# Two-layer transformer trunk with rotary, dilated and differential attention, and gating

A Trainium2 kernel in Tile, and a series of changes to it. Each change is traced through the code, then its result is given.

Weights stream from HBM on the sync queue into three `raw` slots, and the scalar and vector engines split each into a rounded part and a remainder, four `wh` and `wl` slots deep. The main loop walks the first 624 of 640 weight slots, and `last_chunk` walks the rest. In the loop, TensorE accumulates each chunk over 16 contraction tiles in PSUM, and `evac_v`, `evac_rope`, `evac_z` or `evac_o` empties the chunk. `at(slot, f)` places norm factors, attention stages and transposes at fixed slots between the matmuls. Layer 0 uses dilated softmax attention for groups 0 and 1 and differential attention for groups 2 and 3; layer 1 is causal, and the last chunk also applies the final norm. The framework derives all waits from the tiles that each instruction reads and writes, and hands out slots per tag.

## The inputs

The reference program's inputs, by name, type and shape:

~~~text
x: float32 [1, 256, 2048]
norm_ab: float32 [1, 2048]
w_in_ab: float32 [1, 2048, 8192]
w_out_ab: float32 [1, 2048, 2048]
lam_ab: float32 [1, 4, 128]
subln_ab: float32 [1, 256]
norm_c: float32 [1, 2048]
w_in_c: float32 [1, 2048, 8192]
w_out_c: float32 [1, 2048, 2048]
final_norm: float32 [2048]
~~~

## The kernel

This version passes the check below.

~~~python
import math
from contextlib import ExitStack
import concourse.bass as bass
import concourse.tile as tile
from concourse import mybir
from concourse._compat import with_exitstack
F32 = mybir.dt.float32
F32R = mybir.dt.float32r
AF = mybir.ActivationFunctionType
ALU = mybir.AluOpType
AX = mybir.AxisListType
PSUM = bass.MemoryType.PSUM
P = 128
S = 256
D = 2048
KT = D // P
CW = 512
HD = 128
EPS = 1e-6
SCALE = HD ** -0.5
LAM_INIT = 0.8 - 0.6 * math.exp(-0.3 * 0)
AHEAD = 3
WARM = 10
RAW_BUFS = 3
SPLIT_BUFS = 4
def layer_chunks():
    c = []
    for g in range(4):
        qkz = [(kind, g, j, CW // 2) for kind in "qkz" for j in range(2)]
        v = [("v", g, 0, CW)]
        c += v + qkz if g == 0 else qkz + v
    return c + [("o", n, 0, CW) for n in range(4)]
def columns(layer, kind, g, j):
    if kind == "o":
        return g * CW
    if layer == 1:
        base = {"q": 0, "k": 4, "v": 8, "z": 12}[kind]
    elif g < 2:
        base = {"q": 0, "k": 2, "v": 4, "z": 12}[kind]
    else:
        base = {"q": 4, "k": 6, "v": 8, "z": 12}[kind]
    return (base + g) * CW + j * CW // 2
@with_exitstack
def trunk(ctx, tc, x_nat, x_t, w0, o0, w1, o1, g0, g1, gfin, lam, subln, cos_t, sin_t,
          mask_d, mask_c, ident_in, out):
    nc = tc.nc
    const = ctx.enter_context(tc.tile_pool(name="const", bufs=1))
    wpool = ctx.enter_context(tc.tile_pool(name="wpool", bufs=SPLIT_BUFS))
    work = ctx.enter_context(tc.tile_pool(name="work", bufs=1))
    pacc = ctx.enter_context(tc.tile_pool(name="pacc", bufs=2, space=PSUM))
    patt = ctx.enter_context(tc.tile_pool(name="patt", bufs=1, space=PSUM))
    chunks = [(kind, layer, g, j, w) for layer in range(2) for kind, g, j, w in layer_chunks()]
    starts, total = [], 0
    for c in chunks:
        starts.append(total)
        total += c[4] * KT // CW
    wide = {}
    for c, t in zip(chunks, starts):
        for n in range(t // 4, (t + c[4] * KT // CW) // 4):
            wide[n] = c[4]
    n_in = 16 * KT // 4
    n_layer = 20 * KT // 4
    NR = total // 4
    raws, splits = {}, {}
    def source(n):
        layer, i = divmod(n, n_layer)
        return (w0, w1)[layer][i] if i < n_in else (o0, o1)[layer][i - n_in]
    def load(n):
        if n >= NR or n in raws:
            return
        t = wpool.tile([P, 4 * CW], F32, tag="raw", name=f"raw{n}", bufs=RAW_BUFS)
        if n == 0:
            for i in range(3):
                if i != 1:
                    load_x(i)
                nc.sync.dma_start(t[:, (0, 1, 2)[i] * CW:(1, 2, 4)[i] * CW],
                                  source(0)[:, (0, 1, 2)[i] * CW:(1, 2, 4)[i] * CW])
        elif n < 4:
            for a in (0, 2):
                load_x(4 * n + a)
                nc.sync.dma_start(t[:, a * CW:(a + 2) * CW], source(n)[:, a * CW:(a + 2) * CW])
        else:
            nc.sync.dma_start(t, source(n))
        raws[n] = t
        for f in after_load.get(n, ()):
            f()
    def split(m):
        if m >= 2 * NR:
            return
        load(m // 2)
        r = raws[m // 2][:, 2 * (m % 2) * CW:2 * (m % 2 + 1) * CW]
        last = m - 2 * NR + 8
        if 0 <= last < 4:
            h = [xhl[2 * last + i].rearrange("p a b -> p (a b)") for i in range(2)]
            lo = [xhl[8 + 2 * last + i].rearrange("p a b -> p (a b)") for i in range(2)]
        else:
            ht = wpool.tile([P, 2 * CW], F32R, tag="wh", name=f"wh{m}")
            lt = wpool.tile([P, 2 * CW], F32R, tag="wl", name=f"wl{m}")
            w = wide[m // 2]
            h, lo = ([t[:, i:i + w] for i in range(0, 2 * CW, w)] for t in (ht, lt))
        if m < 2 or 0 <= last < 4:
            for i in range(2):
                if m == 0:
                    split_x(0, i, xr(i))
                rr = r[:, i * CW:(i + 1) * CW]
                nc.scalar.activation(h[i], rr, AF.Copy)
                nc.vector.tensor_sub(lo[i], rr, h[i].bitcast(F32))
        else:
            nc.scalar.activation(ht, r, AF.Copy)
            nc.vector.tensor_sub(lt, r, ht.bitcast(F32))
        splits[m] = (h, lo)
    g_sb = const.tile([P, 2, KT], F32, name="g_sb")
    ones = const.tile([P, P], F32, name="ones")
    half = const.tile([P, 1], F32, name="half")
    nc.vector.memset(ones, 1.0)
    nc.vector.memset(half, -0.5)
    warm = work.tile([P, 1], F32, tag="warm", name="warm")
    nc.scalar.activation(warm, half, AF.Tanh)
    xraw = [work.tile([P, 4, S], F32, tag=f"yt{i}", name=f"xraw{i}") for i in range(KT // 4)]
    pw = patt.tile([P, P], F32, tag="O", name="pw")
    for i in range(WARM):
        nc.tensor.matmul(pw, ones, ones, start=True, stop=True)
    def load_x(kt):
        nc.sync.dma_start(xraw[kt // 4][:, kt % 4:kt % 4 + 2], x_t[:, kt:kt + 2])
        if kt == 0:
            nc.sync.dma_start(g_sb[:, 0], g0)
    def xr(kt):
        return xraw[kt // 4][:, kt % 4]
    xhl = [const.tile([P, 2, S], F32R, name=f"x{i}") for i in range(KT)]
    x_ins = []
    def split_x(layer, kt, src):
        g = g_sb[:, layer, kt:kt + 1]
        h, lo = xhl[kt][:, 0], xhl[kt][:, 1]
        x_ins.append(nc.scalar.activation(h, src, AF.Copy, scale=g).ins)
        nc.vector.scalar_tensor_tensor(lo, src, g, h.bitcast(F32), op0=ALU.mult, op1=ALU.subtract)
    x_sb = const.tile([P, 2, D], F32, name="x_sb")
    cosT = const.tile([P, S], F32, name="cosT")
    sinT = const.tile([P, S], F32, name="sinT")
    md = const.tile([P, 3 * P], F32, name="md")
    mc = const.tile([P, 3 * P], F32, name="mc")
    ident = const.tile([P, P], F32, name="ident")
    sub_bc = const.tile([P, S], F32, name="sub_bc")
    lam_bc = work.tile([P, 4, HD], F32, tag="yb", name="lam_bc")
    def ld(dst, src):
        return lambda: nc.sync.dma_start(dst, src)
    after_load = {
        6: [ld(cosT, cos_t), ld(sinT, sin_t), ld(ident, ident_in)],
        9: [ld(md, mask_d), ld(lam_bc.rearrange("p a b -> p (a b)"), lam.to_broadcast([P, 4 * HD]))],
        20: [ld(mc, mask_c), ld(sub_bc, subln.to_broadcast([P, S]))],
        24: [ld(g_sb[:, 1], g1), ld(x_sb, x_nat)],
    }
    for m in range(AHEAD):
        split(m)
        if m:
            split_x(0, 2 * m, xr(2 * m))
            split_x(0, 2 * m + 1, xr(2 * m + 1))
    nlam = const.tile([P, 1], F32, name="nlam")
    cr = const.tile([P, S], F32, name="cr")
    sr = const.tile([P, S], F32, name="sr")
    rbc = const.tile([P, S], F32, name="rbc")
    rn = const.tile([P, 2], F32, name="rn")
    ssq = const.tile([P, 2, 4], F32, name="ssq")
    def rsqrt_mean(dst, sums, n):
        v = work.tile([P, 2], F32, tag="v2", name="v2", bufs=2)
        nc.vector.tensor_scalar(v, sums, 1.0 / n, EPS, op0=ALU.mult, op1=ALU.add)
        nc.gpsimd.tensor_tensor(dst, v, half.to_broadcast([P, 2]), op=ALU.pow)
    def first_r_a():
        with tc.issue_after(x_ins[-1]):
            for t in xraw:
                nc.scalar.activation(t, t, AF.Square)
        for i in (0, 2):
            nc.vector.tensor_add(xraw[i], xraw[i], xraw[i + 1])
        nc.vector.tensor_add(xraw[0], xraw[0], xraw[2])
        nc.vector.tensor_add(xraw[0][:, 0:2], xraw[0][:, 0:2], xraw[0][:, 2:4])
        nc.vector.tensor_add(xraw[0][:, 0], xraw[0][:, 0], xraw[0][:, 1])
    def first_r_b():
        pr = patt.tile([P, 2], F32, tag="O", name="pr0")
        for tt in range(2):
            nc.tensor.matmul(pr[:, tt:tt + 1], xraw[0][:, 0, tt * P:(tt + 1) * P], ones[:, 0:1],
                             start=True, stop=True)
        rsqrt_mean(rn, pr, D)
    def rope_tables():
        nc.vector.tensor_mul(cr, cosT, rbc)
        nc.vector.tensor_mul(sr, sinT, rbc)
    def next_sums():
        s = work.tile([P, 2], F32, tag="s2", name="s2")
        nc.vector.tensor_reduce(s, ssq, axis=AX.X, op=ALU.add)
        rsqrt_mean(rn, s, D)
    def r_tables_a():
        dg = work.tile([P, 2, P], F32, tag="t2", name="dg")
        for tt in range(2):
            nc.vector.tensor_scalar(dg[:, tt], ident, rn[:, tt:tt + 1], None, op0=ALU.mult)
        return dg
    def r_tables_b(dg):
        pr = patt.tile([P, S], F32, tag="O", name="pr")
        nc.tensor.matmul(pr, ones, dg.rearrange("p a b -> p (a b)"), start=True, stop=True)
        nc.vector.tensor_copy(rbc, pr)
        rope_tables()
    def lam_calc():
        pd = work.tile([P, HD], F32, tag="t1", name="lamp")
        sm = work.tile([P, 2], F32, tag="lams", name="lams")
        for i in range(2):
            nc.vector.tensor_tensor_reduce(out=pd, in0=lam_bc[:, 2 * i], in1=lam_bc[:, 2 * i + 1],
                                           scale=1.0, scalar=0.0, op0=ALU.mult, op1=ALU.add,
                                           accum_out=sm[:, i:i + 1])
        e = work.tile([P, 2], F32, tag="lame", name="lame")
        nc.scalar.activation(e, sm, AF.Exp)
        nc.vector.tensor_sub(nlam, e[:, 1:2], e[:, 0:1])
        nc.vector.tensor_scalar(nlam, nlam, -LAM_INIT, None, op0=ALU.add)
    fill = {}
    def at(slot, f, *a):
        fill.setdefault(slot, []).append((f, a))
    yh, yl = [], []
    U, Q, K, V = {}, {}, {}, {}
    def evac_z(ps, layer, g, b):
        if b == 0:
            U[layer, g] = work.tile([P, 4, S], F32, tag="u", name="u")
        u = U[layer, g]
        t = work.tile([P, 2, S], F32, tag="t1", name="zt")
        th = work.tile([P, 2, S], F32, tag="t2", name="zth")
        nc.scalar.activation(th, ps[:, :, S:2 * S], AF.Copy)
        nc.vector.tensor_add(t, ps[:, :, 0:S], th)
        nc.vector.tensor_mul(t, t, rbc[:, None, :].to_broadcast([P, 2, S]))
        nc.scalar.activation(th, t, AF.Tanh, scale=0.5)
        nc.vector.scalar_tensor_tensor(u[:, 2 * b:2 * b + 2], th, 1.0, t, op0=ALU.add, op1=ALU.mult)
    def evac_rope(ps, name, store, layer, g, b):
        a = P if name == "q" else 0
        if b == 0:
            q = work.tile([P, 4, S], F32, tag=name, name=name)
            qh = work.tile([P, 4, S - a], F32R, tag=name + "h", name=name + "h")
            ql = work.tile([P, 4, S - a], F32R, tag=name + "l", name=name + "l")
            store[layer, g] = (q, qh, ql)
        q, qh, ql = store[layer, g]
        hs = slice(2 * b, 2 * b + 2)
        t1 = work.tile([P, 2, S], F32, tag="t1", name="rt1")
        t2 = work.tile([P, 2, S], F32, tag="t2", name="rt2")
        nc.scalar.activation(t1, ps[:, :, S:2 * S], AF.Copy)
        nc.vector.tensor_add(t1, ps[:, :, 0:S], t1)
        nc.scalar.activation(t2[0:64], t1[64:128], AF.Copy)
        nc.scalar.activation(t2[64:128], t1[0:64], AF.Copy)
        nc.vector.tensor_mul(q[:, hs], t1, cr[:, None, :].to_broadcast([P, 2, S]))
        nc.vector.tensor_mul(t2, t2, sr[:, None, :].to_broadcast([P, 2, S]))
        nc.vector.tensor_add(q[:, hs], q[:, hs], t2)
        nc.scalar.activation(qh[:, hs], q[:, hs, a:S], AF.Copy)
        nc.vector.tensor_sub(ql[:, hs], q[:, hs, a:S], qh[:, hs].bitcast(F32))
    def evac_v(ps, layer, g):
        both = layer == 0 and g >= 2
        v = work.tile([P, CW], F32, tag="v", name="v") if not both else None
        vh = work.tile([P, 2, CW], F32R, tag="vh", name="vh")
        vl = work.tile([P, 2, CW], F32R, tag="vl", name="vl")
        for tt in range(2):
            rs = rn[:, tt:tt + 1]
            if tt == 0 or both:
                nc.scalar.activation(vh[:, tt], ps[:, tt], AF.Copy, scale=rs)
                nc.vector.scalar_tensor_tensor(vl[:, tt], ps[:, tt], rs, vh[:, tt].bitcast(F32),
                                               op0=ALU.mult, op1=ALU.subtract)
            else:
                nc.scalar.activation(v, ps[:, tt], AF.Copy, scale=rs)
        V[layer, g] = (v, vh, vl)
    def mm3(out_, lh, ll, rh, rl, start=True, stop=True):
        for i, (l, r) in enumerate(((lh, rh), (lh, rl), (ll, rh))):
            nc.tensor.matmul(out_, l, r, start=start and i == 0, stop=stop and i == 2)
    def softmax(layer, g, h, mask):
        (q, qh, ql), (k, kh, kl) = Q[layer, g], K[layer, g]
        ps = patt.tile([P, 3 * P], F32, tag="S", name="ps_s", bufs=2)
        nc.tensor.matmul(ps[:, 0:P], q[:, h, 0:P], k[:, h, 0:P], start=True, stop=True)
        mm3(ps[:, P:3 * P], qh[:, h], ql[:, h], kh[:, h], kl[:, h])
        st = work.tile([P, 3, 2], F32, tag="st", name="st", bufs=4)
        p = work.tile([P, 3 * P], F32, tag="p", name="p", bufs=3)
        for i, sl in enumerate((slice(0, P), slice(P, 3 * P))):
            nc.vector.tensor_tensor_reduce(out=p[:, sl], in0=ps[:, sl], in1=mask[:, sl], scale=-SCALE,
                                           scalar=3.0e38, op0=ALU.add, op1=ALU.min,
                                           accum_out=st[:, 0, i:i + 1])
        for i, sl in enumerate((slice(0, P), slice(P, 3 * P))):
            nc.scalar.activation(p[:, sl], p[:, sl], AF.Exp, bias=st[:, 0, i:i + 1], scale=-1.0,
                                 accum_out=st[:, 1, i:i + 1])
        nc.vector.reciprocal(st[:, 2], st[:, 1])
        return p, st
    def attn_s(layer, g, h, mask, box):
        p, st = softmax(layer, g, h, mask)
        for i, sl in enumerate((slice(0, P), slice(P, 3 * P))):
            nc.vector.tensor_scalar(p[:, sl], p[:, sl], st[:, 2, i:i + 1], None, op0=ALU.mult)
        box["p"] = p
    def diff_s(layer, g, h, box, which):
        box[which] = softmax(layer, g, 2 * h + which, mc)
        if which == 1:
            (p, st), (p2, st2) = box[0], box[1]
            c = work.tile([P, 2], F32, tag="c2", name="c2", bufs=2)
            nc.vector.tensor_scalar(c, st2[:, 2], nlam, None, op0=ALU.mult)
            for i, sl in enumerate((slice(0, P), slice(P, 3 * P))):
                nc.vector.tensor_scalar(p2[:, sl], p2[:, sl], c[:, i:i + 1], None, op0=ALU.mult)
                nc.vector.scalar_tensor_tensor(p[:, sl], p[:, sl], st[:, 2, i:i + 1], p2[:, sl],
                                               op0=ALU.mult, op1=ALU.add)
            box["p"] = p
    def attn_t(box, both=False):
        pt = patt.tile([P, 3 * P], F32, tag="T", name="ps_t")
        for i in range(3):
            nc.tensor.transpose(pt[:, i * P:(i + 1) * P], box["p"][:, i * P:(i + 1) * P], ident)
        n = 3 * P if both else S
        th = work.tile([P, n], F32R, tag="th", name="th", bufs=4)
        tl = work.tile([P, n], F32R, tag="tl", name="tl", bufs=4)
        nc.scalar.activation(th, pt[:, 0:n], AF.Copy)
        nc.vector.tensor_sub(tl, pt[:, 0:n], th.bitcast(F32))
        t = None
        if not both:
            t = work.tile([P, P], F32, tag="t", name="t", bufs=4)
            nc.scalar.activation(t, pt[:, n:3 * P], AF.Copy)
        box["t"] = (t, th, tl)
    def y_tiles():
        for i in range(4):
            a = work.tile([P, 4, S], F32R, tag=f"yt{i}", name=f"yh{i}")
            b = const.tile([P, 4, S], F32R, name=f"yl{i}")
            for lst, t in ((yh, a), (yl, b)):
                lst += [t[:, j] for j in range(4)]
    def finish_y(kt, src, u, f):
        y = work.tile([P, S], F32, tag="y", name="y", bufs=2)
        nc.vector.scalar_tensor_tensor(y, src, f, u, op0=ALU.mult, op1=ALU.mult)
        nc.scalar.activation(yh[kt], y, AF.Copy)
        nc.vector.tensor_sub(yl[kt], y, yh[kt].bitcast(F32))
    def attn_o(layer, g, h, box):
        (v, vh, vl), (t, th, tl) = V[layer, g], box["t"]
        po = patt.tile([P, S], F32, tag="O", name="po")
        vs = slice(h * HD, (h + 1) * HD)
        mm3(po, vh[:, 0, vs], vl[:, 0, vs], th, tl, stop=False)
        nc.tensor.matmul(po[:, P:S], v[:, vs], t, start=False, stop=True)
        finish_y(4 * g + h, po, U[layer, g][:, h], 0.5)
    def diff_o(layer, g, h, box):
        (_, vh, vl), (_, th, tl) = V[layer, g], box["t"]
        po = patt.tile([P, 2, S], F32, tag="O", name="pdo")
        vs = slice(h * S, (h + 1) * S)
        for i, (tt, kb) in enumerate(((0, 0), (1, 0), (1, 1))):
            ts = slice(i * P, (i + 1) * P)
            mm3(po[:, tt], th[:, ts], tl[:, ts], vh[:, kb, vs], vl[:, kb, vs], start=kb == 0, stop=kb == tt)
        sq = work.tile([P, 2], F32, tag="sq", name="sq", bufs=2)
        yb = work.tile([P, 2, S], F32, tag="yb", name="yb")
        for tt in range(2):
            nc.scalar.activation(yb[:, tt], po[:, tt], AF.Square, accum_out=sq[:, tt:tt + 1])
        rb = work.tile([P, 2], F32, tag="rb", name="rb", bufs=2)
        rsqrt_mean(rb, sq, S)
        for tt in range(2):
            nc.vector.scalar_tensor_tensor(yb[:, tt], po[:, tt], rb[:, tt:tt + 1], sub_bc,
                                           op0=ALU.mult, op1=ALU.mult)
        box["yb"] = yb
    def diff_y(layer, g, h, box):
        yb = box["yb"]
        pt = patt.tile([P, 2, S], F32, tag="T", name="ps_yt")
        for tt in range(2):
            for d in range(2):
                nc.tensor.transpose(pt[:, d, tt * P:(tt + 1) * P], yb[:, tt, d * P:(d + 1) * P], ident)
        for d in range(2):
            finish_y(4 * g + 2 * h + d, pt[:, d], U[layer, g][:, 2 * h + d],
                     0.5 * (1.0 - LAM_INIT))
    def evac_o(ps, layer, n):
        for tt in range(2):
            x = x_sb[:, tt, n * CW:(n + 1) * CW]
            nc.vector.tensor_add(x, ps[:, tt], x)
            j = work.tile([P, CW], F32, tag="t1", name="junk_o")
            nc.scalar.activation(j, x, AF.Square, accum_out=ssq[:, tt, n:n + 1])
    def next_x(n, half_):
        pt = patt.tile([P, 2, S], F32, tag="T", name="ps_xt")
        for i in range(2):
            kt = 4 * n + 2 * half_ + i
            for tt in range(2):
                nc.tensor.transpose(pt[:, i, tt * P:(tt + 1) * P], x_sb[:, tt, kt * P:(kt + 1) * P], ident)
        for i in range(2):
            split_x(1, 4 * n + 2 * half_ + i, pt[:, i])
    gf = []
    def load_gf():
        for i in range(2):
            t = work.tile([P, 2 * CW], F32, tag="qk"[i], name=f"gf{i}")
            nc.scalar.dma_start(t, gfin[:, i * 2 * CW:(i + 1) * 2 * CW].to_broadcast([P, 2 * CW]))
            gf.append(t)
    def times_g(n):
        for tt in range(2):
            x = x_sb[:, tt, n * CW:(n + 1) * CW]
            nc.vector.tensor_mul(x, x, gf[n // 2][:, (n % 2) * CW:(n % 2 + 1) * CW])
    def last_chunk():
        base = 2 * NR - 8
        part = work.tile([P, 2], F32, tag="part", name="part")
        fs = work.tile([P, 2, 4], F32, tag="fs", name="fs")
        c0 = 3 * CW
        for tt, widths in ((0, (CW,)), (1, (CW // 2, CW // 2))):
            nc.vector.memset(fs[:, tt], 0.0)
            at_col = 0
            for i, w in enumerate(widths):
                ps = pacc.tile([P, w], F32, tag="acc", name=f"last{tt}_{i}")
                for kt in range(KT):
                    if tt == 0 and kt % 2 == 0:
                        split(base + kt // 2 + AHEAD)
                    wh, wl = splits[base + kt // 2]
                    cs = slice(at_col, at_col + w)
                    a_h, a_l = yh[kt][:, tt * P:(tt + 1) * P], yl[kt][:, tt * P:(tt + 1) * P]
                    b_h, b_l = wh[kt % 2][:, cs], wl[kt % 2][:, cs]
                    for j, (l, r) in enumerate(((a_h, b_h), (a_h, b_l), (a_l, b_h))):
                        nc.tensor.matmul(ps, l, r, start=kt == 0 and j == 0, stop=kt == KT - 1 and j == 2)
                    if tt == 0:
                        for f, a in fill.pop(4 * NR - KT + kt, []):
                            f(*a)
                if i == 0:
                    s = work.tile([P, 1], F32, tag="s1", name="s1", bufs=2)
                    nc.vector.tensor_reduce(s, ssq[:, tt, 0:3], axis=AX.X, op=ALU.add)
                    nc.vector.tensor_scalar(part[:, tt:tt + 1], s, 1.0 / D, EPS, op0=ALU.mult, op1=ALU.add)
                x = x_sb[:, tt, c0 + at_col:c0 + at_col + w]
                nc.vector.tensor_add(x, ps, x)
                j = work.tile([P, w], F32, tag="t1", name="junk_l")
                nc.scalar.activation(j, x, AF.Square, accum_out=fs[:, tt, i:i + 1])
                if i + 1 < len(widths):
                    nc.vector.tensor_scalar(part[:, tt:tt + 1], fs[:, tt, i:i + 1], 1.0 / D, part[:, tt:tt + 1],
                                            op0=ALU.mult, op1=ALU.add)
                else:
                    nc.vector.tensor_scalar(fs[:, tt, 2:3], fs[:, tt, i:i + 1], 1.0 / D, part[:, tt:tt + 1],
                                            op0=ALU.mult, op1=ALU.add)
                    nc.gpsimd.tensor_tensor(fs[:, tt, 3:4], fs[:, tt, 2:3], half, op=ALU.pow)
                nc.vector.tensor_mul(x, x, gf[1][:, CW + at_col:CW + at_col + w])
                at_col += w
            for n in range(4):
                x = x_sb[:, tt, n * CW:(n + 1) * CW]
                if n % 2 == 0:
                    nc.vector.tensor_scalar(x, x, fs[:, tt, 3:4], None, op0=ALU.mult)
                else:
                    nc.scalar.activation(x, x, AF.Copy, scale=fs[:, tt, 3:4])
                nc.sync.dma_start(out[tt * P:(tt + 1) * P, n * CW:(n + 1) * CW], x)
    at(14, first_r_a)
    at(19, first_r_b)
    at(40, y_tiles)
    at(44, lam_calc)
    box_r = {}
    at(20, lambda: box_r.update(dg=r_tables_a()))
    at(22, lambda: r_tables_b(box_r["dg"]))
    L1 = 4 * n_layer
    at(L1 + 16 * KT + 12, load_gf)
    at(L1 + 3, next_sums)
    at(L1 + 5, lambda: box_r.update(dg=r_tables_a()))
    at(L1 + 8, lambda: r_tables_b(box_r["dg"]))
    for (kind, layer, g, j, w), slot0 in list(zip(chunks, starts))[:-1]:
        ps = pacc.tile([P, 2, CW], F32, tag="acc", name=f"acc{slot0}")
        per = CW // w
        nxt = slot0 + KT // per
        for slot in range(slot0, nxt):
            if slot % 2 == 0:
                split(slot // 2 + AHEAD)
                load((slot // 2 + AHEAD) // 2 + 1)
            if layer == 0 and slot < KT and 2 * AHEAD <= slot + 4 < KT:
                split_x(0, slot + 4, xr(slot + 4))
            wh, wl = splits[slot // 2]
            for i in range(per):
                kt = (slot - slot0) * per + i
                ww = (slot % 2) * per + i
                first, final = kt == 0, kt == KT - 1
                for b in range(2):
                    bs = slice(b * P, (b + 1) * P)
                    if w == CW:
                        a_h, a_l = (yh[kt][:, bs], yl[kt][:, bs]) if kind == "o" else \
                            (xhl[kt][:, 0, bs], xhl[kt][:, 1, bs])
                        mm3(ps[:, b], a_h, a_l, wh[ww], wl[ww], start=first, stop=final)
                    else:
                        xx = xhl[kt].rearrange("p a b -> p (a b)")
                        nc.tensor.matmul(ps[:, b], wh[ww][:, bs], xx, start=first, stop=False,
                                         skip_group_check=True)
                        nc.tensor.matmul(ps[:, b, 0:S], wl[ww][:, bs], xx[:, 0:S], start=False, stop=final,
                                         skip_group_check=True)
            for f, a in fill.pop(slot, []):
                f(*a)
        if kind == "z":
            evac_z(ps, layer, g, j)
        elif kind == "q":
            evac_rope(ps, "q", Q, layer, g, j)
        elif kind == "k":
            evac_rope(ps, "k", K, layer, g, j)
            if j == 0:
                continue
            if layer == 0 and g >= 2:
                for h in range(2):
                    box = {}
                    at(nxt + 1 + 6 * h, diff_s, layer, g, h, box, 0)
                    at(nxt + 3 + 6 * h, diff_s, layer, g, h, box, 1)
                    at(nxt + 8 + 6 * h, attn_t, box, True)
                    at(nxt + 34 + 5 * h, diff_o, layer, g, h, box)
                    at(nxt + 38 + 5 * h, diff_y, layer, g, h, box)
            else:
                for h in range(4):
                    box = {}
                    base = nxt + (16 if g == 0 else 32)
                    at(nxt + 1 + 3 * h, attn_s, layer, g, h, md if layer == 0 else mc, box)
                    at(nxt + 6 + 3 * h, attn_t, box)
                    at(base + 2 + 2 * h, attn_o, layer, g, h, box)
        elif kind == "v":
            if slot0 == 0:
                at(nxt + 5, evac_v, ps, layer, g)
            else:
                evac_v(ps, layer, g)
        else:
            evac_o(ps, layer, g)
            if layer == 0:
                at(nxt + 3, next_x, g, 0)
                at(nxt + 6, next_x, g, 1)
            else:
                at(nxt + 4, times_g, g)
    last_chunk()
def _tables(np):
    inv = (np.float32(1.0) / (np.float32(10000.0) ** (np.arange(0, HD, 2, dtype=np.float32) / np.float32(HD)))
           ).astype(np.float32)
    ang = (np.arange(S, dtype=np.float32)[:, None] * inv[None, :]).astype(np.float32)
    cos, sin = np.cos(ang).astype(np.float32).T, np.sin(ang).astype(np.float32).T
    cos_t = np.concatenate([cos, cos], 0)
    sin_t = np.concatenate([-sin, sin], 0)
    i, j = np.arange(S)[:, None], np.arange(S)[None, :]
    rel = i - j
    ok = rel >= 0
    count = sum((ok & (rel % d == 0) & (rel <= w)).astype(np.float64)
                for w, d in ((128, 1), (512, 4), (2048, 16)))
    dil = np.where(count > 0, np.log(np.maximum(count, 1.0)) / SCALE, -1.0e30).astype(np.float32)
    cau = np.where(ok, 0.0, -1.0e30).astype(np.float32)
    def blocks(m):
        return np.ascontiguousarray(np.concatenate([m[:P, :P], m[P:, :]], 1))
    return (np.ascontiguousarray(cos_t), np.ascontiguousarray(sin_t), blocks(dil), blocks(cau),
            np.eye(P, dtype=np.float32))
def kernel(x, norm_ab, w_in_ab, w_out_ab, lam_ab, subln_ab, norm_c, w_in_c, w_out_c, final_norm):
    import numpy as np
    import concourse.bacc as bacc
    from concourse.bass_utils import run_bass_kernel_spmd
    def weights(w, layer, kinds):
        w = np.asarray(w)[0]
        parts = []
        for kind, g, j, cw in layer_chunks():
            if kind in kinds:
                c0 = columns(layer, kind, g, j)
                n = cw * KT // (4 * CW)
                parts.append(w[:, c0:c0 + cw].reshape(n, KT // n, P, cw).transpose(0, 2, 1, 3).reshape(n, P, 4 * CW))
        return np.ascontiguousarray(np.concatenate(parts))
    xx = np.asarray(x)[0]
    cos_t, sin_t, dil, cau, eye = _tables(np)
    ins = {
        "x_nat": np.ascontiguousarray(xx.reshape(2, P, D).transpose(1, 0, 2)),
        "x_t": np.ascontiguousarray(xx.T.reshape(KT, P, S).transpose(1, 0, 2)),
        "w0": weights(w_in_ab, 0, "qkzv"), "o0": weights(w_out_ab, 0, "o"),
        "w1": weights(w_in_c, 1, "qkzv"), "o1": weights(w_out_c, 1, "o"),
        "g0": np.ascontiguousarray(np.asarray(norm_ab)[0].reshape(KT, P).T),
        "g1": np.ascontiguousarray(np.asarray(norm_c)[0].reshape(KT, P).T),
        "gfin": np.ascontiguousarray(np.asarray(final_norm).reshape(1, D)),
        "lam": np.ascontiguousarray(np.asarray(lam_ab)[0].reshape(1, 4 * HD)),
        "subln": np.ascontiguousarray(np.asarray(subln_ab)[0].reshape(1, S)),
        "cos_t": cos_t, "sin_t": sin_t, "mask_d": dil, "mask_c": cau, "ident_in": eye,
    }
    nc = bacc.Bacc("TRN2", target_bir_lowering=False, num_devices=1)
    arrays, args = {}, []
    for name, a in ins.items():
        arrays[f"in_{name}"] = a
        args.append(nc.dram_tensor(f"in_{name}", a.shape, mybir.dt.from_np(a.dtype), kind="ExternalInput").ap())
    args.append(nc.dram_tensor("out_0", (S, D), F32, kind="ExternalOutput").ap())
    with tile.TileContext(nc) as tc:
        trunk(tc, *args)
    r = run_bass_kernel_spmd(nc, [arrays], core_ids=[0])
    return r.results[0]["out_0"].reshape(1, S, D)
~~~

## The check

Each version is built for the chip and then run in the instruction-level simulator with its race detector on. The run must end, and the outputs must be finite and agree with the reference within bounds. A version can fail by a data race (a PSUM bank conflict among them), a semaphore race, a deadlock, NaN or inf, wrong values, a read of memory that it has not written, or a refusal by the build. The simulator fills memory that was never written with NaN and refuses most reads of bytes that still belong to an earlier tile. Tile gives a tile its slot at its first write; tiles of one tag take their slots in the order in which the code first writes them, while other ready work may be reordered; a deadlock over slots is found when the kernel is built.

## Change 1, to the kernel above

~~~diff
--- before.py
+++ after.py
@@ -20,7 +20,7 @@
 SCALE = HD ** -0.5
 LAM_INIT = 0.8 - 0.6 * math.exp(-0.3 * 0)
 AHEAD = 3
-WARM = 10
+WARM = 9
 RAW_BUFS = 3
 SPLIT_BUFS = 4
 def layer_chunks():
@@ -116,22 +116,20 @@
     nc.vector.memset(half, -0.5)
     warm = work.tile([P, 1], F32, tag="warm", name="warm")
     nc.scalar.activation(warm, half, AF.Tanh)
+    nc.sync.dma_start(g_sb[:, 0], g0)
     xraw = [work.tile([P, 4, S], F32, tag=f"yt{i}", name=f"xraw{i}") for i in range(KT // 4)]
     pw = patt.tile([P, P], F32, tag="O", name="pw")
     for i in range(WARM):
         nc.tensor.matmul(pw, ones, ones, start=True, stop=True)
     def load_x(kt):
         nc.sync.dma_start(xraw[kt // 4][:, kt % 4:kt % 4 + 2], x_t[:, kt:kt + 2])
-        if kt == 0:
-            nc.sync.dma_start(g_sb[:, 0], g0)
     def xr(kt):
         return xraw[kt // 4][:, kt % 4]
     xhl = [const.tile([P, 2, S], F32R, name=f"x{i}") for i in range(KT)]
-    x_ins = []
     def split_x(layer, kt, src):
         g = g_sb[:, layer, kt:kt + 1]
         h, lo = xhl[kt][:, 0], xhl[kt][:, 1]
-        x_ins.append(nc.scalar.activation(h, src, AF.Copy, scale=g).ins)
+        nc.scalar.activation(h, src, AF.Copy, scale=g)
         nc.vector.scalar_tensor_tensor(lo, src, g, h.bitcast(F32), op0=ALU.mult, op1=ALU.subtract)
     x_sb = const.tile([P, 2, D], F32, name="x_sb")
     cosT = const.tile([P, S], F32, name="cosT")
@@ -157,28 +155,32 @@
     nlam = const.tile([P, 1], F32, name="nlam")
     cr = const.tile([P, S], F32, name="cr")
     sr = const.tile([P, S], F32, name="sr")
-    rbc = const.tile([P, S], F32, name="rbc")
-    rn = const.tile([P, 2], F32, name="rn")
+    rr = const.tile([P, S + 2], F32, name="rr")
+    rbc, rn = rr[:, 0:S], rr[:, S:S + 2]
     ssq = const.tile([P, 2, 4], F32, name="ssq")
     def rsqrt_mean(dst, sums, n):
         v = work.tile([P, 2], F32, tag="v2", name="v2", bufs=2)
         nc.vector.tensor_scalar(v, sums, 1.0 / n, EPS, op0=ALU.mult, op1=ALU.add)
         nc.gpsimd.tensor_tensor(dst, v, half.to_broadcast([P, 2]), op=ALU.pow)
     def first_r_a():
-        with tc.issue_after(x_ins[-1]):
-            for t in xraw:
-                nc.scalar.activation(t, t, AF.Square)
+        for t in xraw:
+            nc.scalar.activation(t, t, AF.Square)
         for i in (0, 2):
             nc.vector.tensor_add(xraw[i], xraw[i], xraw[i + 1])
         nc.vector.tensor_add(xraw[0], xraw[0], xraw[2])
         nc.vector.tensor_add(xraw[0][:, 0:2], xraw[0][:, 0:2], xraw[0][:, 2:4])
         nc.vector.tensor_add(xraw[0][:, 0], xraw[0][:, 0], xraw[0][:, 1])
     def first_r_b():
-        pr = patt.tile([P, 2], F32, tag="O", name="pr0")
-        for tt in range(2):
-            nc.tensor.matmul(pr[:, tt:tt + 1], xraw[0][:, 0, tt * P:(tt + 1) * P], ones[:, 0:1],
+        sums = xraw[0][:, 0]
+        pr = patt.tile([P, S + 2], F32, tag="O", name="pr0")
+        nc.tensor.matmul(pr[:, 0:S], ones, sums, start=True, stop=True)
+        for tt in range(2):
+            nc.tensor.matmul(pr[:, S + tt:S + tt + 1], sums[:, tt * P:(tt + 1) * P], ones[:, 0:1],
                              start=True, stop=True)
-        rsqrt_mean(rn, pr, D)
+        v = work.tile([P, S + 2], F32, tag="t1", name="v0")
+        nc.vector.tensor_scalar(v, pr, 1.0 / D, EPS, op0=ALU.mult, op1=ALU.add)
+        nc.gpsimd.tensor_tensor(rr, v, half.to_broadcast([P, S + 2]), op=ALU.pow)
+        rope_tables()
     def rope_tables():
         nc.vector.tensor_mul(cr, cosT, rbc)
         nc.vector.tensor_mul(sr, sinT, rbc)
@@ -211,7 +213,7 @@
     def at(slot, f, *a):
         fill.setdefault(slot, []).append((f, a))
     yh, yl = [], []
-    U, Q, K, V = {}, {}, {}, {}
+    U, Q, K, V, PT = {}, {}, {}, {}, {}
     def evac_z(ps, layer, g, b):
         if b == 0:
             U[layer, g] = work.tile([P, 4, S], F32, tag="u", name="u")
@@ -503,7 +505,7 @@
     ang = (np.arange(S, dtype=np.float32)[:, None] * inv[None, :]).astype(np.float32)
     cos, sin = np.cos(ang).astype(np.float32).T, np.sin(ang).astype(np.float32).T
     cos_t = np.concatenate([cos, cos], 0)
-    sin_t = np.concatenate([-sin, sin], 0)
+    sin_t = np.concatenate([sin, -sin], 0)
     i, j = np.arange(S)[:, None], np.arange(S)[None, :]
     rel = i - j
     ok = rel >= 0
~~~

The change computes rbc and rn together in one tile rr inside first_r_b, loads g0 earlier, drops the issue_after ordering and one warm-up matmul, and swaps the sign halves of sin_t. Two things are to be checked: whether rr holds layer 0's values whenever evac_v, evac_z and rope_tables read it, and whether sin_t's signs match the half swap that evac_rope writes into t2.

`first_r_b` runs in slot 19. `ones` against `sums` puts each token's sum of squares into `pr[:, 0:S]` on every partition, and the two narrow matmuls put the same sums by token on partitions. One pow writes all 258 columns of `rr`. `evac_v` reads `rn` in slot 21, `evac_rope` first runs after slot 23 and `evac_z` after slot 55. `r_tables_a` and `r_tables_b` in slots 20 and 22 rebuild the same `rbc`, `cr` and `sr` from `rn`. `rr` holds the right values at every read.

`evac_rope` is untouched. It puts `t1[64:128]` into `t2[0:64]` and `t1[0:64]` into `t2[64:128]`, then multiplies by `sr`. With halves q1 and q2, rotation needs q1·cos − q2·sin in rows 0 to 63, so those rows need −sin.

`sin_t = np.concatenate([sin, -sin], 0)` gives q1·cos + q2·sin there and q2·cos − q1·sin below. A score should be (q1k1 + q2k2)·cos((i−j)θ) + (q1k2 − q2k1)·sin((i−j)θ). The second term now changes sign for every i ≠ j, so softmax weighs the wrong keys and the outputs are wrong.

Verdict: it gives wrong values.

Result: the version gave wrong values.

~~~text
output 0 (1, 256, 2048): relative error 1.383e+00 (under 2e-2 is asked for); farthest at (0, 159, 189): 7.711120128631592 for -13.900999069213867
~~~

## Change 2, to the kernel above

~~~diff
--- before.py
+++ after.py
@@ -20,7 +20,7 @@
 SCALE = HD ** -0.5
 LAM_INIT = 0.8 - 0.6 * math.exp(-0.3 * 0)
 AHEAD = 3
-WARM = 10
+WARM = 9
 RAW_BUFS = 3
 SPLIT_BUFS = 4
 def layer_chunks():
@@ -116,22 +116,20 @@
     nc.vector.memset(half, -0.5)
     warm = work.tile([P, 1], F32, tag="warm", name="warm")
     nc.scalar.activation(warm, half, AF.Tanh)
+    nc.sync.dma_start(g_sb[:, 0], g0)
     xraw = [work.tile([P, 4, S], F32, tag=f"yt{i}", name=f"xraw{i}") for i in range(KT // 4)]
     pw = patt.tile([P, P], F32, tag="O", name="pw")
     for i in range(WARM):
         nc.tensor.matmul(pw, ones, ones, start=True, stop=True)
     def load_x(kt):
         nc.sync.dma_start(xraw[kt // 4][:, kt % 4:kt % 4 + 2], x_t[:, kt:kt + 2])
-        if kt == 0:
-            nc.sync.dma_start(g_sb[:, 0], g0)
     def xr(kt):
         return xraw[kt // 4][:, kt % 4]
     xhl = [const.tile([P, 2, S], F32R, name=f"x{i}") for i in range(KT)]
-    x_ins = []
     def split_x(layer, kt, src):
         g = g_sb[:, layer, kt:kt + 1]
         h, lo = xhl[kt][:, 0], xhl[kt][:, 1]
-        x_ins.append(nc.scalar.activation(h, src, AF.Copy, scale=g).ins)
+        nc.scalar.activation(h, src, AF.Copy, scale=g)
         nc.vector.scalar_tensor_tensor(lo, src, g, h.bitcast(F32), op0=ALU.mult, op1=ALU.subtract)
     x_sb = const.tile([P, 2, D], F32, name="x_sb")
     cosT = const.tile([P, S], F32, name="cosT")
@@ -165,9 +163,8 @@
         nc.vector.tensor_scalar(v, sums, 1.0 / n, EPS, op0=ALU.mult, op1=ALU.add)
         nc.gpsimd.tensor_tensor(dst, v, half.to_broadcast([P, 2]), op=ALU.pow)
     def first_r_a():
-        with tc.issue_after(x_ins[-1]):
-            for t in xraw:
-                nc.scalar.activation(t, t, AF.Square)
+        for t in xraw:
+            nc.scalar.activation(t, t, AF.Square)
         for i in (0, 2):
             nc.vector.tensor_add(xraw[i], xraw[i], xraw[i + 1])
         nc.vector.tensor_add(xraw[0], xraw[0], xraw[2])
@@ -211,7 +208,7 @@
     def at(slot, f, *a):
         fill.setdefault(slot, []).append((f, a))
     yh, yl = [], []
-    U, Q, K, V = {}, {}, {}, {}
+    U, Q, K, V, PT = {}, {}, {}, {}, {}
     def evac_z(ps, layer, g, b):
         if b == 0:
             U[layer, g] = work.tile([P, 4, S], F32, tag="u", name="u")
~~~

The change issues the g0 load before the warm-up, runs one warm-up matmul fewer, removes x_ins and the issue_after block around the squares, and adds an unused dictionary PT. Two things are to be checked: whether g_sb[:, 0] is written before split_x first reads it, and whether each in-place Square in first_r_a stays behind all split_x reads of its xraw tile.

`nc.sync.dma_start(g_sb[:, 0], g0)` now stands right after the Tanh warm-up and fills all 16 columns of layer 0. The first reader is `split_x(0, 0, xr(0))`, traced inside `split(0)` in the later loop `for m in range(AHEAD)`. Its scalar `scale=g` and its vector operand `g` both read those bytes, so each carries a tracked read-after-write wait on the transfer's completion. `g_sb[:, 0]` is written before it is read.

Tile `xraw[i]` holds kt 4i to 4i+3. Each kt is read by one activation and one `scalar_tensor_tensor`, which makes 8 reads per tile. kt 0 to 5 are traced ahead of the main loop and kt 6 to 15 in slots 2 to 11. `at(14, first_r_a)` traces the Squares after all of them. Each Square overwrites `t` in place, so it gets a write-after-read dependency on all 8 reads of its tile, scalar and vector alike.

`WARM` only repeats an overwriting matmul into `pw`, both uses of `x_ins` go together, and `PT` issues no instruction.

Verdict: it passes the check.

Result: the version passed the check.

## Change 3, to the kernel above

~~~diff
--- before.py
+++ after.py
@@ -165,9 +165,8 @@
         nc.vector.tensor_scalar(v, sums, 1.0 / n, EPS, op0=ALU.mult, op1=ALU.add)
         nc.gpsimd.tensor_tensor(dst, v, half.to_broadcast([P, 2]), op=ALU.pow)
     def first_r_a():
-        with tc.issue_after(x_ins[-1]):
-            for t in xraw:
-                nc.scalar.activation(t, t, AF.Square)
+        for t in xraw:
+            nc.scalar.activation(t, t, AF.Square)
         for i in (0, 2):
             nc.vector.tensor_add(xraw[i], xraw[i], xraw[i + 1])
         nc.vector.tensor_add(xraw[0], xraw[0], xraw[2])
~~~

The change removes the issue_after block from first_r_a, so the four Square activations on xraw carry no explicit edge to the last split_x activation. Two things are to be checked: whether each in-place Square still waits for all split_x reads of its xraw tile, and whether the scalar order left to the scheduler lets every wait on raw, wh and wl slots clear.

The `split_x` calls on `xraw` are traced for kt 0 to 5 ahead of the main loop and for kt 6 to 15 in slots 2 to 11; `at(14, first_r_a)` comes later. Each kt is read by a scalar Copy and a vector `scalar_tensor_tensor`, 8 reads per tile. `nc.scalar.activation(t, t, AF.Square)` writes the tile it reads, so the tracked write-after-read dependencies hold it behind those 8 reads on both engines.

`RAW_BUFS = 3`, so `raw3` takes the slot of `raw0`, freed by `split(0)` and `split(1)`. The sync lines of `load(3)` bring kt 12 to 15, `split_x` reads them, and only then can the Square of `xraw[3]` start. That chain leads to the Square, which takes no new slot because its output is the resident tile.

From the Squares the edges lead on: adds, `rn`, `evac_v` in slot 21, the accumulator for the chunk at slot 24, then `split(16)`, which reuses the `wh` and `wl` slots of `split(12)`. Every edge runs from an instruction traced earlier to one traced later, and only ready work is reordered, so every slot wait clears.

Verdict: it passes the check.

Result: the version passed the check.

## Change 4, on top of change 2

~~~diff
--- before.py
+++ after.py
@@ -155,8 +155,8 @@
     nlam = const.tile([P, 1], F32, name="nlam")
     cr = const.tile([P, S], F32, name="cr")
     sr = const.tile([P, S], F32, name="sr")
-    rbc = const.tile([P, S], F32, name="rbc")
-    rn = const.tile([P, 2], F32, name="rn")
+    rr = const.tile([P, S + 2], F32, name="rr")
+    rbc, rn = rr[:, 0:S], rr[:, S:S + 2]
     ssq = const.tile([P, 2, 4], F32, name="ssq")
     def rsqrt_mean(dst, sums, n):
         v = work.tile([P, 2], F32, tag="v2", name="v2", bufs=2)
@@ -171,11 +171,16 @@
         nc.vector.tensor_add(xraw[0][:, 0:2], xraw[0][:, 0:2], xraw[0][:, 2:4])
         nc.vector.tensor_add(xraw[0][:, 0], xraw[0][:, 0], xraw[0][:, 1])
     def first_r_b():
-        pr = patt.tile([P, 2], F32, tag="O", name="pr0")
-        for tt in range(2):
-            nc.tensor.matmul(pr[:, tt:tt + 1], xraw[0][:, 0, tt * P:(tt + 1) * P], ones[:, 0:1],
+        sums = xraw[0][:, 0]
+        pr = patt.tile([P, S + 2], F32, tag="O", name="pr0")
+        nc.tensor.matmul(pr[:, 0:S], ones, sums, start=True, stop=True)
+        for tt in range(2):
+            nc.tensor.matmul(pr[:, S + tt:S + tt + 1], sums[:, tt * P:(tt + 1) * P], ones[:, 0:1],
                              start=True, stop=True)
-        rsqrt_mean(rn, pr, D)
+        v = work.tile([P, S + 2], F32, tag="t1", name="v0")
+        nc.vector.tensor_scalar(v, pr, 1.0 / D, EPS, op0=ALU.mult, op1=ALU.add)
+        nc.gpsimd.tensor_tensor(rr, v, half.to_broadcast([P, S + 2]), op=ALU.pow)
+        rope_tables()
     def rope_tables():
         nc.vector.tensor_mul(cr, cosT, rbc)
         nc.vector.tensor_mul(sr, sinT, rbc)
@@ -422,8 +427,6 @@
     at(40, y_tiles)
     at(44, lam_calc)
     box_r = {}
-    at(20, lambda: box_r.update(dg=r_tables_a()))
-    at(22, lambda: r_tables_b(box_r["dg"]))
     L1 = 4 * n_layer
     at(L1 + 16 * KT + 12, load_gf)
     at(L1 + 3, next_sums)
~~~

The change makes rbc and rn slices of one tile rr, fills both in first_r_b along with cr and sr, and drops layer 0's r_tables_a and r_tables_b calls. Two things are to be checked: whether pr keeps all its columns through three start=True matmuls in one bank, and whether rr, cr and sr are written before layer 0's evacuations read them and rebuilt for layer 1.

`pr` is 258 fp32 columns, 1032 bytes, inside one 2 KiB bank. The three matmuls write columns 0 to 255, 256 and 257, each a complete group with `start=True` and `stop=True`. The Trainium skill's page "PSUM — Partial Sum Buffer" states that such a first matmul clears written-bits over the bank but not data. Nothing accumulates afterwards, so all 258 columns keep their values when `nc.vector.tensor_scalar(v, pr, ...)` reads them. `v` lies in SBUF, where GpSimd can read it for the pow.

`ones` against `sums` gives each token's sum on every partition, which the pow turns into `rbc`; the narrow matmuls give it by token on partitions, which becomes `rn`. `load(6)` in slot 14 brings `cosT` and `sinT`, and slot 19 writes `rr`, `cr` and `sr`. `evac_v` reads `rn` in slot 21 and `evac_rope` starts after slot 23, where `rt1` takes the `t1` slot that `v0` left.

For layer 1, `next_sums` rewrites `rn` at `L1 + 3` and `r_tables_b` rewrites `rbc`, `cr` and `sr` at `L1 + 8`, ahead of the evacuations after slots `L1 + 15` and `L1 + 23`.

Verdict: it passes the check.

Result: the version passed the check.

## Change 5, on top of change 4

~~~diff
--- before.py
+++ after.py
@@ -20,7 +20,7 @@
 SCALE = HD ** -0.5
 LAM_INIT = 0.8 - 0.6 * math.exp(-0.3 * 0)
 AHEAD = 3
-WARM = 9
+WARM = 10
 RAW_BUFS = 3
 SPLIT_BUFS = 4
 def layer_chunks():
@@ -123,6 +123,8 @@
         nc.tensor.matmul(pw, ones, ones, start=True, stop=True)
     def load_x(kt):
         nc.sync.dma_start(xraw[kt // 4][:, kt % 4:kt % 4 + 2], x_t[:, kt:kt + 2])
+        if kt == 0:
+            nc.sync.dma_start(g_sb[:, 0], g0)
     def xr(kt):
         return xraw[kt // 4][:, kt % 4]
     xhl = [const.tile([P, 2, S], F32R, name=f"x{i}") for i in range(KT)]
@@ -427,6 +429,8 @@
     at(40, y_tiles)
     at(44, lam_calc)
     box_r = {}
+    at(20, lambda: box_r.update(dg=r_tables_a()))
+    at(22, lambda: r_tables_b(box_r["dg"]))
     L1 = 4 * n_layer
     at(L1 + 16 * KT + 12, load_gf)
     at(L1 + 3, next_sums)
~~~

The change restores ten warm-up matmuls, issues the g0 load a second time in load_x, and schedules r_tables_a and r_tables_b again at slots 20 and 22 after the new first_r_b. Two things are to be checked: whether g_sb[:, 0] is loaded ahead of split_x's first read, and whether the second computation leaves layer 0's correct values in rbc, cr and sr for evac_rope and evac_z.

The version it starts from issues `nc.sync.dma_start(g_sb[:, 0], g0)` after the Tanh warm-up, and the diff keeps that line. `load_x(0)` now issues the same transfer again. It runs inside `load(0)`, which `split(0)` calls before its `split_x(0, i, xr(i))`. The two DMAs carry the same bytes, the second has a tracked write-after-write dependency on the first, and `split_x` waits for both. The tenth warm-up matmul overwrites `pw` once more.

Slot 19 writes `rr`, `cr` and `sr`. Slot 20 forms `dg`, `ident` scaled per partition by `rn`. In slot 22 `ones` against `dg` sums one nonzero entry per column, so `pr[p, s]` is the factor of token s on every partition, the value `rbc` already holds, up to rounding. `rope_tables()` then repeats the same products, with tracked dependencies on slot 19's reads and writes.

`evac_v` in slot 21 reads `rn`, which slots 20 and 22 leave alone. `evac_rope` first runs after slot 23 and `evac_z` after slot 55. `dg` leaves the `t2` slot after its matmul in slot 22, before `rt2` needs it, so layer 0 reads correct factors throughout.

Verdict: it passes the check.

Result: the version passed the check.
